# A change to a kernel

A Trainium2 kernel in raw Bass. Each change is traced through the code before it is run; then its result is given, and at the end why.

## The inputs

From the reference program:

~~~python
D_MODEL = 2048
BATCH = 1
SEQ = 512
DEPTH = 1
HEAD_DIM = D_MODEL // 16
N_HEADS_MOBA = 6
N_HEADS_FOX = 6
N_HEADS_MEM = 4
W_MOBA = N_HEADS_MOBA * HEAD_DIM
W_FOX = N_HEADS_FOX * HEAD_DIM
W_MEM = N_HEADS_MEM * HEAD_DIM
MIX_WIDTH = W_MOBA + W_FOX + W_MEM
IN_WIDTH = 4 * W_MOBA + 4 * W_FOX + N_HEADS_FOX + 2 * W_MEM
N_MEM = 256
MOBA_BLOCK = 256
MOBA_TOPK = 3
MOBA_Q_CHUNK = 16
FOX_Q_BLOCK = 128
T5_BUCKETS = 32
T5_MAX_DIST = 128
EPS = 1e-6
NEG = -1e30
kernel_name = "hybrid_moba_fox_memory_parallel_heads"
_drawn_inputs = setup_inputs
def setup_inputs(seed: int = 0) -> dict:
    key = jax.random.key(seed)
    ks = jax.random.split(key, 11)
    f32 = jnp.float32
    x = jax.random.normal(ks[0], (BATCH, SEQ, D_MODEL), f32)
    mem = jax.random.normal(ks[1], (BATCH, N_MEM, D_MODEL), f32)
    w_in = jax.random.normal(ks[2], (DEPTH, D_MODEL, IN_WIDTH), f32) * D_MODEL ** -0.5
    b_forget = 2.0 + 0.5 * jax.random.normal(ks[3], (DEPTH, N_HEADS_FOX), f32)
    w_mem_kv = jax.random.normal(ks[4], (DEPTH, D_MODEL, 2 * W_MEM), f32) * D_MODEL ** -0.5
    w_out = jax.random.normal(ks[5], (DEPTH, MIX_WIDTH, D_MODEL), f32) * MIX_WIDTH ** -0.5
    g_pre = 1.0 + 0.1 * jax.random.normal(ks[6], (DEPTH, D_MODEL), f32)
    g_post = 1.0 + 0.1 * jax.random.normal(ks[7], (DEPTH, D_MODEL), f32)
    g_mem = 1.0 + 0.1 * jax.random.normal(ks[8], (DEPTH, D_MODEL), f32)
    rel_bias = 0.5 * jax.random.normal(ks[9], (N_HEADS_MOBA, T5_BUCKETS), f32)
    return {"x": x, "mem": mem, "w_in": w_in, "b_forget": b_forget, "w_mem_kv": w_mem_kv,
            "w_out": w_out, "g_pre": g_pre, "g_post": g_post, "g_mem": g_mem,
            "rel_bias": rel_bias}
def setup_inputs(seed=0):
    import zlib
    import numpy as np
    out = dict(_drawn_inputs(seed))
    spreads = {}
    factors = {'g_mem': 2.897}
    for name, (base, spread) in spreads.items():
        noise = np.random.default_rng([zlib.crc32(name.encode()), seed]).standard_normal(out[name].shape)
        drawn = base * np.exp(spread * noise) if base else spread * noise
        out[name] = jnp.asarray(drawn.astype(out[name].dtype))
    for name, factor in factors.items():
        out[name] = (out[name] * factor).astype(out[name].dtype)
    return out
~~~

## The kernel

This version passes the check below. Parts that the changes do not touch are left out, as marked.

~~~python
import math
from contextlib import ExitStack
import numpy as np
import concourse.bass as bass
from concourse import mybir
F32 = mybir.dt.float32
F32R = mybir.dt.float32r
BF16 = mybir.dt.bfloat16
ALU = mybir.AluOpType
ACTF = mybir.ActivationFunctionType
AX_X = mybir.AxisListType.X
P = 128
D = 2048
S = 512
T2 = S // 2
KT = D // P
KH = KT // 2
QB = S // P
NMEM = 256
MB = NMEM // P
DH = 128
NA, NB, NM = 6, 6, 4
# ... lines 23 to 39 left out
STRIPS_MEM = 2 * NM
# ... lines 41 to 50 left out
TOK_A, TOK_B, TOK_C, TOK_D, TOK_E, TOK_F, TOK_G = range(7)
R11, R21, R22, R12 = range(4)
WHOLE = {TOK_A: 0, TOK_D: 1, TOK_F: 2}
LATE = {TOK_B: 0, TOK_C: 1, TOK_E: 2, TOK_G: 3}
Y_PART = {TOK_A: (0, 0), TOK_B: (0, 0), TOK_D: (1, 0), TOK_E: (0, 1), TOK_F: (1, 1), TOK_G: (1, 0)}
Y_ORDER = [TOK_A, TOK_D, TOK_B, TOK_C, TOK_E, TOK_G, TOK_F]
LATE_ORDER = [TOK_B, TOK_C, TOK_E, TOK_G]
PIECE_OF = {TOK_A: R11, TOK_D: R12, TOK_G: R22}
SUM_OF = {TOK_B: 0, TOK_C: 1, TOK_E: 2, TOK_F: 3}
SUM_USER = [TOK_B, TOK_C, TOK_E, TOK_F]
DRAM_SUM = {TOK_B: ((1, 0), (1, 1)), TOK_C: (None, (0, 0)), TOK_E: ((0, 0), (1, 0)), TOK_F: (None, (0, 1))}
# ... lines 62 to 73 stand in the diff
def quarters_of(p):
    return [n for n in range(len(SUM_QUARTERS)) if 2 + 3 * n // 4 == p]
def operand(p, i):
# ... lines 77 to 79 left out
OUT_PRODUCTS = [(0, TOK_A), (0, TOK_D), (1, TOK_A)] + [
    (g, i) for g in range(OUT_GROUPS) for i in (TOK_B, TOK_C, TOK_E, TOK_F) + ((TOK_D,) if g else ()) + (TOK_G,)]
STEPS = [(g, i, j) for g, i in OUT_PRODUCTS for j in ((0, 2, 3, 1) if (g, i) == (0, TOK_D) else range(SUBS))]
STEP_OF = {step: n for n, step in enumerate(STEPS)}
# ... lines 84 to 128 left out
def build(nc, x, mem, w_in, b_forget, w_mem_kv, w_out, g_pre, g_post, g_mem, rel_bias, buckets, out):
    ctx = ExitStack()
    with ctx:
# ... lines 132 to 151 left out
        vT, vT_at = place("vT", [P, S], F32)
# ... lines 153 to 171 left out
        stage, _ = place("stage", [P, 4, D], F32, at=ws_at)
        parts_f32, _ = place("parts_f32", [P, 4, KH, 2, T2], F32, at=late_at)
        pT_mem, _ = place("pT_mem", [P, 2, MB, S], F32R, at=pT_at)
        kmv, kmv_at = place("kmv", [P, 4 * NM, NMEM], F32R, at=pT_at + 4 * 2 * MB * S)
        waste, _ = place("waste", [P, D], BF16, at=kmv_at + 4 * 8 * NMEM)
        waste_mem, _ = place("waste_mem", [P, D], BF16, at=kmv_at + 4 * 12 * NMEM)
        rstd_mem, _ = place("rstd_mem", [P, NMEM], F32, at=sm_at)
        rstd_diag, _ = place("rstd_diag", [P, MB, P], F32, at=sm_at + 4 * NMEM)
        k_mem, _ = place("k_mem", [P, NMEM], F32, at=bias_low_at)
        gain_rows, _ = place("gain_rows", [KT, 2, P], F32, at=bias_low_at + 4 * NMEM)
# ... lines 182 to 191 left out
        gpost, _ = place("gpost", [P, D], F32, at=gate_at)
        o_sb = [place("o_sb0", [P, QB, 2, S], F32, at=pT_at)[0], place("o_sb1", [P, QB, 2, S], F32, at=tok_at)[0]]
        xres = [place(f"xres{s}", [P, D], F32, at=at)[0]
                for s, at in enumerate([late_at + 4 * D * n for n in (2, 3, 0, 1)])]
# ... lines 196 to 198 left out
            both = both_parts(i)
            return both[:, :, 0], both[:, :, 1]
        def token_f32(i):
# ... lines 202 to 207 stand in the diff
            return p >= NM
        def merge_count(p, i):
            return 3 * (p - NM) + [TOK_D, TOK_F, TOK_G].index(i) + 1
        def pb(name):
            return ctx.enter_context(nc.psum_tensor(name, [P, S], F32))
        d_ps = [pb("d_ps0"), pb("d_ps1")]
        c_ps = pb("c_ps")
        e_ps = pb("e_ps")
# ... lines 216 to 219 left out
        v_mem_ps = [c_ps, e_ps]
# ... lines 221 to 238 left out
        gain_rows_landed = sem("gain_rows_landed")
        mem_landed = [[sem(f"mem_landed{t}{h}") for h in range(2)] for t in range(MB)]
# ... lines 241 to 257 left out
        used = sem("used")
        mem_free = sem("mem_free")
# ... lines 260 to 266 left out
        late_f32 = sem("late_f32")
# ... lines 268 to 274 left out
        rstd_spread = sem("rstd_spread")
        k_taken = sem("k_taken")
# ... lines 277 to 299 left out
        k_hi = sem("k_hi")
# ... lines 301 to 338 left out
        def token_tile(t):
            return mem[0, P * t:P * (t + 1), :] if t < MB else x[0, P * (t - MB):P * (t - MB + 1), :]
# ... lines 341 to 373 left out
        def product_done(engine, g, i, b):
            if b == 0:
                engine.wait_ge(half_done, OUT_PRODUCTS.index((g, i)) + 1)
            else:
                engine.wait_ge(used, product_end(g, i))
# ... lines 379 to 385 left out
        def _(sp):
            def load_tile(t):
                if t == 4:
                    sp.wait_ge(bank_turned, 8)
                    sp.wait_ge(squares_done, 1)
# ... lines 391 to 401 stand in the diff
                    sp.wait_ge(lo_done, out_operand(STEPS[before - PIECES]) + 1)
                elif before >= MEM_PIECES:
                    p, j = divmod(before - MEM_PIECES, 4)
                    if j == R22:
                        sp.wait_ge(lo_done, operand(p, TOK_G) + 1)
                    else:
                        sp.wait_ge(sum_done, 4 * p + (4 if j == R12 else 3))
                elif before >= 0:
                    sp.wait_ge(lo_done, before + 1)
                sp.dma_start(raw_tile(m).rearrange("p (k n) -> p k n", n=src.shape[-1]), src
                             ).then_inc(raw_landed[m % RAW], 16)
            for t in range(STRIPS_MEM):
# ... lines 414 to 419 left out
                if t == 2:
                    sp.dma_start(relT[0:BUCKETS], rel_bias.rearrange("h b -> b h"),
                                 allow_slow_non_contiguous=True).then_inc(rel_landed, 16)
                    sp.dma_start(hot[:], buckets).then_inc(rel_landed, 16)
                    sp.dma_start(bfor[:], b_forget.rearrange("a h -> h a"),
                                 allow_slow_non_contiguous=True).then_inc(forget_landed, 16)
                    sp.dma_start(wf_raw[:], w_in_v[:, :, COL_F:COL_F + NB]).then_inc(forget_landed, 16)
            def store_y(head):
                sp.wait_ge(y_raw, head.hh + 1)
                sp.dma_start(y_dram[P * head.y_tile:P * (head.y_tile + 1), :], ybuf[:]).then_inc(y_stored, 16)
            def load_bias(head):
                a = head.a
                if a > 0:
                    sp.wait_ge(negmax_ready, head.scores)
# ... lines 434 to 437 left out
                sp.dma_start(bias[:], src).then_inc(bias_landed, 16)
            def copy_quarter(n):
                g, i, j = SUM_QUARTERS[n]
                if n > 1:
                    sp.wait_ge(sum_added, 16 * (n - 1))
                src = sum_dram[g, CHAINED[i]] if i in CHAINED else w_out_block(g, *DRAM_SUM[i][0])
                sp.dma_start(rows_of(sum_dram[g, i], j), rows_of(src, j)).then_inc(sum_copied[n % 2], 16)
            for p in range(PAIRS):
# ... lines 446 to 456 left out
                if p == NM + 1:
                    sp.wait_ge(f_scan, 1)
                    sp.dma_start(negc_dram, fbuf[:, 1, :]).then_inc(negc_stored, 16)
                    sp.wait_ge(negc_stored, 16)
# ... lines 461 to 465 left out
                if p == 0:
                    sp.wait_ge(table_copied, 2)
                    sp.dma_start(table_dram, table[:]).then_inc(table_stored, 16)
                if p == 1:
                    sp.wait_ge(table_stored, 16)
# ... lines 471 to 473 left out
                if p == NM:
                    sp.wait_ge(toep_stored, 16)
            store_y(ABHead(NAB - 2))
            def load_steps(first, end):
                for n in range(first, end):
                    g, i, j = STEPS[n]
                    if i in SUM_OF and j == 0:
                        sp.wait_ge(sum_added, 16 * (SUM_QUARTERS.index((g, i, SUBS - 1)) + 1))
                    load(PIECES + n, rows_of(out_block(g, i), j).rearrange("(e p) n -> p e n", p=P))
            def load_y(i):
                k, t = Y_PART[i]
                sp.wait_ge(used, operand(last_pair, i) + 1)
# ... lines 486 to 488 left out
            sp.wait_ge(y_stored, 16 * (NH - 1))
# ... lines 490 to 501 left out
            def load_x(s):
                sp.dma_start(xres[s][:], x[0, P * s:P * (s + 1), :]).then_inc(xres_landed[s], 16)
            sp.wait_ge(used, product_end(1, TOK_B))
# ... lines 505 to 507 left out
            sp.wait_ge(used, product_end(1, TOK_C))
# ... lines 509 to 511 left out
            for n, s in enumerate((2, 3, 0, 1)):
                for j in range(OCH):
                    sp.wait_ge(final_done, OCH * n + j + 1)
                    sp.dma_start(out[0, P * s:P * (s + 1), S * j:S * (j + 1)], result_tile(s, j)
                                 ).then_inc(out_stored, 16)
            sp.wait_ge(out_stored, 16 * OCH * QB)
        @block.tensor
        def _(pe):
            def three(dst, lhs, rhs, start, stop):
                pe.matmul(dst, lhs[0], rhs[0], start=start, stop=False, skip_group_check=True)
                pe.matmul(dst, lhs[1], rhs[0], start=False, stop=False, skip_group_check=True)
                return pe.matmul(dst, lhs[0], rhs[1], start=False, stop=stop, skip_group_check=True)
# ... lines 524 to 531 stand in the diff
                    for k in range(KH):
# ... lines 533 to 539 stand in the diff
                        between()
            def product(p, i):
                bank = {TOK_B: e_ps, TOK_F: e_ps, TOK_D: c_ps}.get(i, d_ps[p % 2])
                if i == TOK_A and p >= 2:
                    second_taken(pe, p - 2)
                if i == TOK_B and p == 0:
                    pe.wait_ge(v_ready, NM)
                if i == TOK_B and p >= 1:
# ... lines 548 to 574 left out
                last.then_inc(used, 1)
            def turn_tiles(pair, half):
                for b in range(4 * half, 4 * half + 4):
                    n = 8 * pair + b
                    if b % 4 == 0:
                        for i in range(2):
                            if pair == 0:
                                pe.wait_ge(mem_landed[i][half], 16)
# ... lines 583 to 588 left out
                    for j in range(2):
                        kt = 2 * b + j
# ... lines 591 to 594 left out
            def turn_v_mem(m):
                pe.wait_ge(mem_free, NM + m + 1)
                if m > 1:
                    pe.wait_ge(v_ready, m - 1)
                for b in range(MB):
                    last = pe.transpose(v_mem_ps[m % 2][:, P * b:P * (b + 1)], vT[:, P * b:P * (b + 1)], ident[:])
                last.then_inc(v_turned, 1)
# ... lines 602 to 648 left out
            def prob_times_v(head):
                pe.wait_ge(pt_ready, head.pt + (2 if head.memory else 3))
                pe.wait_ge(v_ready, head.v + 1)
                bank = pt_ps[0]
                nb = MB if head.memory else QB
                for hl_v, hl_p in ((0, 0), (1, 0), (0, 1)):
                    for kb in range(nb):
                        first = 0 if head.memory else P * kb
                        if head.memory:
                            v = kmv[:, 2 * NM + 2 * head.m + hl_v, P * kb:P * (kb + 1)]
                        else:
                            v = kv[:, S * (2 + hl_v) + P * kb:S * (2 + hl_v) + P * (kb + 1)]
                        last = pe.matmul(bank[:, first:S], v, pT[:, hl_p, kb, first:S] if not head.memory else
                                         pT_mem[:, hl_p, kb, first:S],
                                         start=(hl_v, hl_p, kb) == (0, 0, 0), stop=(hl_p == 1 and kb == nb - 1),
                                         skip_group_check=True)
                last.then_inc(pv_done, 1)
# ... lines 666 to 671 stand in the diff
            pe.wait_ge(pool_consts, 1)
            for i in range(WARM_UP):
                pe.matmul(mem_ps[i % 4][:], waste[:, 0:P], waste[:, 0:S], start=True, stop=True)
            pe.wait_ge(pool_consts, 4)
            pe.wait_ge(gain_rows_landed, 32)
            for i in range(2):
                pe.transpose(d_ps[0][:, KT * i:KT * (i + 1)], gain_rows[:, i], ident[0:KT, 0:KT]
                             ).then_inc(gain_turned, 1)
# ... lines 680 to 691 stand in the diff
            pe.wait_ge(gain_copied, 1)
            for t in range(STRIPS_MEM):
                strip(t, lambda: between(t))
                if t == 3:
                    make_tables()
                if t == NM + 1:
                    pe.wait_ge(table_copied, 2)
                if t > NM:
                    turn_v_mem(t - 1 - NM)
            pe.wait_ge(bank_taken, TURNS - 3)
            pe.wait_ge(wf_ready, 1)
            def forget_gates(which, i, cols, first=False, final=False):
                halves = token_operand(i)
                for k in range(KH):
                    for h in range(2):
                        last = pe.matmul(f_ps[0:38, cols], wf[:, which, k], halves[h][:, k], start=first and k + h == 0,
                                         stop=final and k == KH - 1 and h == 1, skip_group_check=True)
# ... lines 709 to 717 stand in the diff
                head = head_before(p)
                if head is None:
                    return
# ... lines 721 to 730 stand in the diff
                        scores(head, (0, 1))
                    if i == 4:
# ... lines 733 to 743 left out
            for p in range(PAIRS):
                for i in range(PRODUCTS):
                    product(p, i)
                    if p == 0 and i == TOK_D:
                        pe.wait_ge(late_ready, LATE_ORDER.index(TOK_E) + 1)
                        forget_gates(2, TOK_E, slice(T2, S), final=True).then_inc(f_done, 1)
                    attention(p, i)
            def out_passes(g, i, j, b, bank):
                w = out_slot((g, i, j)).rearrange("p h (e n) -> p h e n", e=2)
                hi, lo = token_operand(i)
                cols = slice(P * b, P * (b + 1))
# ... lines 755 to 780 left out
            for n, (g, i, j) in enumerate(STEPS):
                bank = {TOK_D: out_c, TOK_B: out_e, TOK_F: out_e}.get(i, out_d[g])
# ... lines 783 to 792 left out
                if n == 1:
                    for b in range(2):
                        before_block(g, i, b)
                        for k in range(2):
# ... lines 797 to 799 left out
                            if b == 1:
                                last.then_inc(used, 1)
# ... lines 802 to 814 left out
                last.then_inc(used, 1)
# ... lines 816 to 834 left out
        def _(act):
            def hi(n, dst, src):
                act.activation(dst, src, ACTF.Copy).then_inc(hi_done, 1)
            def hi_mem(n):
                act.wait_ge(raw_landed[n % RAW], 16 * (n // RAW + 1))
                if n >= RING:
                    act.wait_ge(used, n - RING + 1)
                hi(n, ring[:, n % RING, 0], raw_tile(n))
# ... lines 843 to 866 left out
            def squares(t):
                if t >= MB:
                    act.wait_ge(stage_landed[t - MB], 16)
                    act.wait_ge(squares_done, t - 1)
                act.activation(waste[:], stage[:, t % 4], ACTF.Square, accum_out=sq[:, t:t + 1]
                               ).then_inc(squares_done, 1)
            def root(count, col, n=1, source=squares_done):
                act.wait_ge(source, count)
                act.activation(stat[:, 1, col:col + n], sq[:, col:col + n], ACTF.Sqrt, scale=1.0 / D, bias=eps[:]
                               ).then_inc(root_done, 1)
            def hi_memory(b0, b1):
                for b in range(b0, b1):
                    act.wait_ge(bank_turned, b + 1)
                    for j in range(2):
                        kt = 2 * b + j
                        last = act.activation(mem_tile(0, kt), turn_ps(0, b)[:, T2 * j:T2 * (j + 1)],
                                              ACTF.Copy, scale=gains[:, 0, kt:kt + 1])
                    last.then_inc(bank_hi, 1)
            def take_tokens(pair, half):
                for b in range(4 * half, 4 * half + 4):
                    act.wait_ge(bank_turned, 8 * pair + b + 1)
                    for j in range(2):
                        kt = 2 * b + j
# ... lines 890 to 903 left out
            def hi_late(i):
                if i == TOK_B:
                    act.wait_ge(used, MEM_PIECES)
                    act.wait_ge(bank_taken, TURNS)
                if i == TOK_G:
                    act.wait_ge(late_f32, 1)
                act.activation(late[:, LATE[i], :, 0], token_f32(i), ACTF.Copy).then_inc(late_hi, 1)
            def take_product(p, i):
                if i in (TOK_A, TOK_B, TOK_C):
                    act.wait_ge(used, operand(p, i) + 1)
                cols = slice(0, S if packed(p) else T2)
                parts = slice(0, 2 if packed(p) else 1)
                if i == TOK_A:
                    if p > 0:
                        first_taken(act, p - 1, 0)
                    act.activation(c_ps[:, cols], d_ps[p % 2][:, cols], ACTF.Copy, scale=-1.0).then_inc(c_seeded, 1)
                if i == TOK_B:
                    if p > 0:
                        late_half_taken(p - 1)
                    act.activation(five[:, parts], halves(e_ps)[:, parts], ACTF.Copy, scale=-1.0).then_inc(five_taken, 1)
                if i == TOK_C:
# ... lines 925 to 928 left out
                    act.activation(one_six[:, parts], halves(d_ps[p % 2])[:, parts], ACTF.Copy).then_inc(six_taken, 1)
# ... lines 930 to 934 left out
            def low_half(p, i):
                act.wait_ge(used, operand(p, i) + 1)
# ... lines 937 to 940 left out
                bank = {TOK_D: c_ps, TOK_F: e_ps, TOK_G: d_ps[p % 2]}[i]
                act.activation(one_six[:, int(i == TOK_F)], bank[:, T2:S], ACTF.Copy).then_inc(low_taken, 1)
            def first_strip(p, i):
                half, bank = (0, c_ps) if i == TOK_D else (1, e_ps)
                cols = slice(T2 * half, T2 * (half + 1))
# ... lines 946 to 949 left out
                else:
                    act.wait_ge(used, operand(p, i) + 1)
# ... lines 952 to 954 left out
                act.activation(q[:, 0, cols], bank[:, 0:T2], ACTF.Copy, scale=SCALE).then_inc(q_hi, 1)
            def second_strip(p, i):
                late = i == TOK_E
                cols = slice(T2, S) if late else slice(0, T2)
# ... lines 959 to 961 left out
                else:
                    if packed(p):
                        act.wait_ge(merged, merge_count(p, TOK_G))
                    else:
                        act.wait_ge(used, operand(p, i) + 1)
                    src = d_ps[p % 2][:, 0:T2]
                if p >= NM and (p - NM) % 2 == 0:
                    if late:
                        act.wait_ge(scores_done, ABHead((p - NM) // 2).scores)
                    act.activation(kv[:, cols], src, ACTF.Copy).then_inc(k_hi, 1)
# ... lines 972 to 975 left out
                act.activation(gate[:, cols], src, ACTF.Tanh, scale=0.5).then_inc(gate_tanh, 1)
            def hi_v(count, dst, src):
                act.wait_ge(v_turned, count + 1)
                act.activation(dst, src, ACTF.Copy).then_inc(v_hi, 1)
            def hi_v_mem(m):
                hi_v(m, kmv[:, 2 * NM + 2 * m], v_mem_ps[m % 2][:, 0:NMEM])
            def exps(head, i):
                act.wait_ge(negmax_ready, head.scores + i + 1)
                if head.memory:
# ... lines 985 to 988 left out
                    for qb in (2 * i, 2 * i + 1):
                        cols = slice(NMEM * (qb % 2), NMEM * (qb % 2 + 1))
# ... lines 991 to 997 left out
            def normalise(head, pair):
                act.wait_ge(rinv_ready, 2 * head.hh + pair + 1)
                for qb in (2 * pair, 2 * pair + 1):
                    if head.memory:
                        part_ = prob[:, pair, NMEM * (qb % 2):NMEM * (qb % 2 + 1)]
                    else:
                        part_ = prob[:, qb % 2, 0:P * (qb + 1)]
                    act.activation(part_, part_, ACTF.Copy, scale=rinv[:, qb:qb + 1]).then_inc(prob_ready, 1)
            def hi_pt(head, g):
                act.wait_ge(pt_turned, head.pt + g + 1)
                for src, kbs, qs in turned(g, head.memory):
                    last = act.activation(turned_p(head.memory)[:, 0, kbs, qs],
# ... lines 1010 to 1058 stand in the diff
                    act.activation(wf[:, 0, :, 0:NB], wf_raw[:, 0:KH], ACTF.Copy, scale=-1.0)
# ... lines 1060 to 1069 stand in the diff
                if i in (TOK_D, TOK_F, TOK_G) and packed(p):
                    low_half(p, i)
                if i in (TOK_D, TOK_F):
# ... lines 1073 to 1075 left out
            def after_operand(p, i):
# ... lines 1077 to 1082 left out
                if p == 0 and i == TOK_E:
                    act.wait_ge(f_done, 1)
                    act.activation(fbuf[:, 1], f_ps[32:32 + NB, :], ACTF.Copy).then_inc(f_low, 1)
                if p == 0 and i == TOK_G:
                    act.wait_ge(f_neg, 1)
                    act.activation(fbuf[:, 1], fbuf[:, 2], ACTF.Exp).then_inc(f_exp, 1)
                head = head_before(p)
                if head is not None and head.memory:
                    if i == 1:
                        exps(head, 0)
                        exps(head, 1)
# ... lines 1094 to 1100 stand in the diff
                    if i == 2:
                        exps(head, 0)
                        exps(head, 1)
# ... lines 1104 to 1139 left out
            def square(g, i, b):
# ... lines 1141 to 1153 left out
                act.activation(waste_o[:], src, ACTF.Square, accum_out=part[:, s, n:n + 1]).then_inc(part_done, 1)
            def out_taken(g, i):
                if i == TOK_A:
# ... lines 1157 to 1160 left out
                    for b in range(2):
                        product_done(act, g, i, b)
                        act.activation(out_c[b][:], out_d[g][b][:], ACTF.Copy, scale=-1.0).then_inc(out_seeded, 1)
                if i == TOK_B:
# ... lines 1165 to 1168 left out
                    for b in range(2):
                        product_done(act, g, i, b)
                        act.activation(out_five[:, b], out_e[b][:], ACTF.Copy, scale=-1.0).then_inc(out_five_taken, 1)
                if i == TOK_C:
                    if g > 0:
                        act.wait_ge(out_less_six, 2 * g)
                    for b in range(2):
                        product_done(act, g, i, b)
                        act.activation(out_six[:, b], out_d[g][b][:], ACTF.Copy).then_inc(out_six_taken, 1)
# ... lines 1178 to 1223 left out
        def _(dve):
            steps = [0]
            def chain(ins):
                steps[0] += 1
                ins.then_inc(stat_step, 1)
                dve.wait_ge(stat_step, steps[0])
            def minus(dst, a_, hi_):
                return dve.tensor_tensor(dst, a_, hi_.bitcast(F32), ALU.subtract)
            def lo_mem(n):
                dve.wait_ge(hi_done, n + 1)
                minus(ring[:, n % RING, 1], raw_tile(n), ring[:, n % RING, 0]).then_inc(lo_done, 1)
            def add_weights(p, i):
                if i not in SUM_OF:
                    return
                s = SUM_OF[i]
                for j in {0: (R21, R22), 1: (R11,), 2: (R11, R21), 3: (R12,)}[s]:
                    m = piece(p, j)
                    dve.wait_ge(raw_landed[m % RAW], 16 * (m // RAW + 1))
                before = 4 * p + s - SUMS
                if before >= 0:
                    dve.wait_ge(lo_done, operand(before // 4, SUM_USER[before % 4]) + 1)
                if s == 1:
                    dve.wait_ge(sum_done, 4 * p + 1)
                elif s == 3:
                    dve.wait_ge(sum_done, 4 * p + 2)
                elif s == 0 and p > 0:
                    dve.wait_ge(sum_done, 4 * p)
                one, two = {0: (raw_tile(piece(p, R21)), raw_tile(piece(p, R22))),
                            1: (sum_tile(p, 0), raw_tile(piece(p, R11))),
                            2: (raw_tile(piece(p, R11)), raw_tile(piece(p, R21))),
                            3: (sum_tile(p, 1), raw_tile(piece(p, R12)))}[s]
                dve.tensor_tensor(sum_tile(p, s), one, two, ALU.add).then_inc(sum_done, 1)
            def lo_operand(p, i):
                n = operand(p, i)
                dve.wait_ge(hi_done, n + 1)
                src = sum_tile(p, SUM_OF[i]) if i in SUM_OF else raw_tile(piece(p, PIECE_OF[i]))
                minus(ring[:, n % RING, 1], src, ring[:, n % RING, 0]).then_inc(lo_done, 1)
            def lo_out(step):
                dve.wait_ge(hi_done, out_operand(step) + 1)
                slot = out_slot(step)
                minus(slot[:, 1], raw_tile(out_piece(step)), slot[:, 0]).then_inc(lo_done, 1)
            def rstd(count, col, meanwhile=lambda: None, n=1):
                c = slice(col, col + n)
                dve.tensor_scalar(stat[:, 0, c], sq[:, c], 1.0 / D, EPS, ALU.mult, ALU.add)
                meanwhile()
                dve.wait_ge(root_done, count)
                chain(dve.reciprocal(stat[:, 2, c], stat[:, 1, c]))
                if n == 1:
                    chain(dve.scalar_tensor_tensor(out=stat[:, 3, c], in0=stat[:, 2, c], scalar=stat[:, 2, c],
                                                   in1=stat[:, 0, c], op0=ALU.mult, op1=ALU.mult))
                else:
                    chain(dve.tensor_tensor(stat[:, 3, c], stat[:, 2, c], stat[:, 2, c], ALU.mult))
                    chain(dve.tensor_tensor(stat[:, 3, c], stat[:, 3, c], stat[:, 0, c], ALU.mult))
                chain(dve.tensor_scalar(stat[:, 3, c], stat[:, 3, c], -0.5, 1.5, ALU.mult, ALU.add))
                chain(dve.tensor_tensor(stat[:, 4, c], stat[:, 2, c], stat[:, 3, c], ALU.mult))
            def scale_tile(t):
                dve.wait_ge(squares_done, t)
                rstd(t, t)
                one = stage[:, t % 4]
                dve.tensor_scalar(one, one, stat[:, 4, t:t + 1], None, ALU.mult).then_inc(tile_scaled, 1)
            def lo_memory(b0, b1):
                for b in range(b0, b1):
                    dve.wait_ge(bank_hi, b + 1)
                    for j in range(2):
                        kt = 2 * b + j
                        last = dve.scalar_tensor_tensor(
                            out=mem_tile(1, kt), in0=turn_ps(0, b)[:, T2 * j:T2 * (j + 1)],
                            scalar=gains[:, 0, kt:kt + 1], in1=mem_tile(0, kt).bitcast(F32),
                            op0=ALU.mult, op1=ALU.subtract)
                    last.then_inc(bank_taken, 1)
            def take_tokens(pair, half):
# ... lines 1295 to 1300 stand in the diff
                        k = kt % KH
                        src = turn_ps(pair, b)[:, T2 * j:T2 * (j + 1)]
                        g, g_neg = gains[:, 1, kt:kt + 1], gains_neg[:, kt:kt + 1]
                        def scaled(dst, by, other, op):
                            return dve.scalar_tensor_tensor(out=dst, in0=src, scalar=by, in1=other, op0=ALU.mult, op1=op)
                        if (pair, half) != (2, 0):
                            i, by = {(1, 0): (TOK_A, g_neg), (1, 1): (TOK_D, g), (2, 1): (TOK_F, g)}[(pair, half)]
                            last = scaled(tok[:, WHOLE[i], k, 1], by, tok[:, WHOLE[i], k, 0].bitcast(F32), ALU.subtract)
# ... lines 1309 to 1314 left out
            def lo_late(i):
                dve.wait_ge(late_hi, LATE_ORDER.index(i) + 1)
                minus(late[:, LATE[i], :, 1], token_f32(i), late[:, LATE[i], :, 0]).then_inc(late_ready, 1)
            def gated(head):
# ... lines 1319 to 1322 left out
                bank = pt_ps[0]
                dve.scalar_tensor_tensor(out=ybuf[:], in0=bank[:], scalar=0.5, in1=gate[:], op0=ALU.mult,
                                         op1=ALU.mult).then_inc(y_raw, 1)
            def take_product(p, i):
# ... lines 1327 to 1332 left out
                if i == TOK_E:
                    dve.wait_ge(used, operand(p, i) + 1)
# ... lines 1335 to 1340 left out
            def merge(p, i):
                dve.wait_ge(low_taken, merge_count(p, i))
                bank = {TOK_D: c_ps, TOK_F: e_ps, TOK_G: d_ps[p % 2]}[i]
# ... lines 1344 to 1351 left out
            def first_strip(p, i):
# ... lines 1353 to 1355 left out
                half, bank = (0, c_ps) if i == TOK_D else (1, e_ps)
                cols = slice(T2 * half, T2 * (half + 1))
                dve.wait_ge(q_hi, 2 * head.hh + half + 1)
                dve.scalar_tensor_tensor(out=q[:, 1, cols], in0=bank[:, 0:T2], scalar=SCALE, in1=q[:, 0, cols].bitcast(F32),
                                         op0=ALU.mult, op1=ALU.subtract).then_inc(q_ready, 1)
            def second_strip(p, i):
                late = i == TOK_E
                cols = slice(T2, S) if late else slice(0, T2)
                low_cols = slice(S + cols.start, S + cols.stop)
                src = five[:, 0] if late else d_ps[p % 2][:, 0:T2]
                if p >= NM and (p - NM) % 2 == 0:
                    head = ABHead((p - NM) // 2)
                    count = 2 * head.a + (1 if late else 2)
                    dve.wait_ge(k_hi, NM + count)
                    minus(kv[:, low_cols], src, kv[:, cols]).then_inc(k_ready, 1)
# ... lines 1371 to 1374 left out
                dve.scalar_tensor_tensor(out=gate[:, cols], in0=gate[:, cols], scalar=1.0, in1=src, op0=ALU.add,
                                         op1=ALU.mult).then_inc(gate_ready, 1)
            def copy_v_mem(t):
# ... lines 1378 to 1384 stand in the diff
            def lo_v_mem(m):
                lo_v(m, kmv[:, 2 * NM + 2 * m + 1], v_mem_ps[m % 2][:, 0:NMEM], kmv[:, 2 * NM + 2 * m])
            def row_max(head, i):
                dve.wait_ge(scores_done, head.scores + i + 1)
                if head.memory:
                    two = slice(2 * i, 2 * i + 2)
# ... lines 1391 to 1393 left out
                    dve.tensor_scalar(negmax[:, two], rowmax[:, two], -1.0, None, ALU.mult).then_inc(negmax_ready, 1)
# ... lines 1395 to 1411 left out
            def lo_pt(head, g):
                dve.wait_ge(pt_hi, head.pt + g + 1)
                for src, kbs, qs in turned(g, head.memory):
                    last = minus(turned_p(head.memory)[:, 1, kbs, qs], turned_bank(g, head.memory)[:, src].rearrange(
                        "p (k t) -> p k t", k=kbs.stop - kbs.start), turned_p(head.memory)[:, 0, kbs, qs])
                last.then_inc(pt_ready, 1)
            dve.memset(relT[BUCKETS:BUCKETS + 1, :], 1.0).then_inc(mask_row_ready, 1)
            dve.wait_ge(gain_turned, 2)
# ... lines 1420 to 1471 stand in the diff
                    dve.wait_ge(forget_landed, 32)
                    dve.tensor_tensor(wf_sum[:], wf_raw[:, 0:KH], wf_raw[:, KH:KT], ALU.add).then_inc(wf_cleared, 1)
                if t == 5:
                    dve.wait_ge(wf_hi, 1)
                    dve.wait_ge(wf_cleared, 2)
                    dve.scalar_tensor_tensor(out=wf[:, 0, :, 32:32 + NB], in0=wf_raw[:, 0:KH], scalar=-1.0,
                                             in1=wf[:, 0, :, 0:NB].bitcast(F32), op0=ALU.mult, op1=ALU.subtract)
                    minus(wf[:, 1, :, 32:32 + NB], wf_raw[:, KH:KT], wf[:, 1, :, 0:NB])
# ... lines 1480 to 1491 stand in the diff
                last = len(SERIES) + 3
                if n > last:
                    return
                dve.wait_ge(f_series, n + 1)
                if n == 0:
                    dve.tensor_tensor(e, e, p, ALU.mult).then_inc(f_series, 1)
                elif n == 1:
                    dve.tensor_tensor(s2, e, e, ALU.mult).then_inc(f_series, 1)
                elif n == 2:
                    dve.tensor_scalar(p, s2, SERIES[0], None, ALU.mult).then_inc(f_series, 1)
# ... lines 1502 to 1507 left out
                else:
                    dve.wait_ge(f_pool, 4)
                    dve.tensor_tensor(z, p, z, ALU.subtract).then_inc(f_parts, 1)
# ... lines 1511 to 1521 left out
            def after_operand(p, i):
# ... lines 1523 to 1545 left out
                if head is not None and head.memory:
                    if i == 0:
                        row_max(head, 0)
                        row_max(head, 1)
# ... lines 1550 to 1556 stand in the diff
                        gated(head)
                elif head is not None and p == head.pair_g:
                    if i == 1:
# ... lines 1560 to 1587 left out
            def add_y(i, one, two, op):
                dve.tensor_tensor(token_f32(i), token_f32(one), token_f32(two), op).then_inc(y_sum, 1)
            def last_gated():
                dve.wait_ge(pv_done, NH)
                dve.wait_ge(gate_ready, 2 * NH)
                dve.wait_ge(used, OPERANDS)
# ... lines 1594 to 1597 left out
            def y_work(n):
# ... lines 1599 to 1607 left out
                if n == 6:
                    dve.wait_ge(y_landed[TOK_B], 16)
# ... lines 1610 to 1616 left out
                if n == 9:
                    dve.wait_ge(y_sum, 2)
                    lo_y(TOK_B, 5).then_inc(y_ready, 1)
# ... lines 1620 to 1622 left out
                if n == 11:
                    dve.wait_ge(y_sum, 3)
                    lo_y(TOK_C, 6).then_inc(y_ready, 1)
# ... lines 1626 to 1633 left out
            def gain(g, i, b):
# ... lines 1635 to 1641 left out
                dve.tensor_tensor(o, src, gpost[:, S * n:S * (n + 1)], ALU.mult).then_inc(o_gained, 1)
# ... lines 1643 to 1695 left out
        def _(pool):
# ... lines 1697 to 1707 left out
            def chain(ins):
                steps[0] += 1
                ins.then_inc(f_pool, 1)
                pool.wait_ge(f_pool, steps[0])
# ... lines 1712 to 1759 left out
~~~

## The check

Each version is built for the chip and then run in the instruction-level simulator with its race detector on. The run must end, and the outputs must be finite and agree with the reference within bounds. A version can fail by a data race, a semaphore race, a deadlock, NaN or inf, wrong values, a read of memory that it has not written, or a refusal by the build. The simulator fills memory that was never written with NaN and refuses most reads of bytes that still belong to an earlier tile. The race detector takes semaphore waits and drains, with what follows from them, as order. Queue order serves between TensorE's matmuls and transposes, except in the row-tile case below; on another engine it does not order a compute instruction's write after an earlier compute instruction's read, whatever the distance. It also counts as data races, when nothing orders them, two engines on one PSUM bank and 32-partition quadrant, reads included; two matmuls from different row tiles of one tiling mode into one bank and quadrant; and two Pool instructions in which different Q7 cores both read or both write the same 16 partitions, the cores being counted from each operand's start partition. A wait on an engine's compute instruction covers its earlier compute instructions. Most reads of SBUF or PSUM bytes last written under another tensor's name are refused, padding included.

## Change 1, to the kernel above

~~~diff
--- before.py
+++ after.py
@@ -62,12 +62,14 @@
 CHAINED = {TOK_C: TOK_B, TOK_F: TOK_C}
 SUM_QUARTERS = [(g, i, j) for i in (TOK_B, TOK_E, TOK_C, TOK_F) for g in (0, 1) for j in range(4)]
 LOAD_DURING = {1: 2, 2: 3, 3: 4, 4: 5}
-SQUARE_DURING = {0: 2, 1: 3, 2: 4, 3: 5}
-SCALE_DURING = {1: 2, 2: 3, 3: 4, 4: 5}
+SQUARE_DURING = LOAD_DURING
+SCALE_DURING = LOAD_DURING
+KEYS_DURING = {2: (0,), 3: (1, 2), 4: (3,)}
 TURN_DURING = {3: (1, 0), 4: (1, 1), 5: (2, 0), 6: (2, 1)}
 TURNS = 8 * TILES // 2
 WARM_UP = 12
-KEEP_WARM = 14
+KEEP_WARM = 4
+BETWEEN_HALVES = 10
 SERIES = [1.0 / (2 * k + 1) for k in range(8, 0, -1)]
 LOW_AT = [P * i * (i + 1) // 2 for i in range(QB - 1)]
 MASK_PARTS = QB + QB - 2
@@ -202,6 +204,9 @@
             return parts_f32[:, LATE[i], :, 1] if i in LATE else whole_f32[:, WHOLE[i], :, 1]
         def mem_tile(part, kt):
             return late[:, 2 * part + kt // KH, kt % KH, 0]
+        def mem_strip(t):
+            half = t // 2 % 2
+            return d_ps[t % 2][:, NMEM * half:NMEM * (half + 1)]
         def halves(bank):
             return bank[:].rearrange("p (h t) -> p h t", h=2)
         def packed(p):
@@ -391,11 +396,10 @@
                 if t == 5:
                     sp.wait_ge(mem_squared, 1)
                 sp.dma_start(stage[:, t % 4], token_tile(t)).then_inc(stage_landed[t - MB], 16)
-            for i, g in enumerate((g_mem, g_pre)):
-                sp.dma_start(gain_rows[:, i], g.rearrange("a (k p) -> (a k) p", p=P)).then_inc(gain_rows_landed, 16)
             def load_memory(half):
                 cols = slice(D // 2 * half, D // 2 * (half + 1))
-                sp.dma_start(stage[:, 1, cols], token_tile(1)[:, cols]).then_inc(mem_landed[1][half], 16)
+                for i in range(MB):
+                    sp.dma_start(stage[:, i, cols], token_tile(i)[:, cols]).then_inc(mem_landed[i][half], 16)
             def load(m, src):
                 before = m - RAW
                 if before >= PIECES:
@@ -524,8 +528,8 @@
             def weights(n):
                 return ring[:, n % RING].rearrange("p h (k m) -> p h k m", m=P)
             def strip(t, between):
-                if t >= 2:
-                    pe.wait_ge(mem_free, t - 1)
+                if t >= 4:
+                    pe.wait_ge(mem_free, t - 3)
                 for half in range(2):
                     pe.wait_ge(lo_done, 2 * t + half + 1)
                     w = weights(2 * t + half)
@@ -533,7 +537,7 @@
                         kt = KH * half + k
                         if t == 0 and k % 2 == 0:
                             pe.wait_ge(bank_taken, kt // 2 + 1)
-                        last = three(d_ps[t % 2][:, 0:NMEM], (w[:, 0, k], w[:, 1, k]), (mem_tile(0, kt), mem_tile(1, kt)),
+                        last = three(mem_strip(t), (w[:, 0, k], w[:, 1, k]), (mem_tile(0, kt), mem_tile(1, kt)),
                                      kt == 0, kt == KT - 1)
                     last.then_inc(used, 1)
                     if half == 0:
@@ -666,6 +670,7 @@
             def make_tables():
                 pe.wait_ge(mask_row_ready, 1)
                 pe.wait_ge(rel_landed, 32)
+                pe.wait_ge(mem_free, 1)
                 for bank, lo_, hi_ in table_banks:
                     pe.matmul(bank[0:NA, 0:hi_ - lo_], relT[:], hot[:, lo_:hi_], start=True, stop=True
                               ).then_inc(table_made, 1)
@@ -680,12 +685,14 @@
             for i in range(KEEP_WARM):
                 pe.matmul(mem_ps[i % 4][:], waste[:, 0:P], waste[:, 0:S], start=True, stop=True)
             turn_tiles(0, 0)
+            for i in range(BETWEEN_HALVES):
+                pe.matmul(v_mem_ps[i % 2][:], waste[:, 0:P], waste[:, 0:S], start=True, stop=True)
             turn_tiles(0, 1)
             def spread_rstd():
                 pe.wait_ge(diag_ready, MB)
                 pe.matmul(c_ps[:, 0:NMEM], ones[:], rstd_diag[:], start=True, stop=True).then_inc(rstd_spread, 1)
             def between(t):
-                if t == 1:
+                if t == 2:
                     spread_rstd()
                 if t in TURN_DURING:
                     turn_tiles(*TURN_DURING[t])
@@ -709,9 +716,9 @@
                 return last
             forget_gates(0, TOK_A, slice(0, T2), first=True)
             forget_gates(1, TOK_D, slice(0, T2))
-            turn_v_mem(NM - 1)
             pe.wait_ge(bank_taken, TURNS)
             forget_gates(3, TOK_F, slice(T2, S))
+            turn_v_mem(NM - 1)
             pe.wait_ge(v_ready, NM - 1)
             pe.matmul(c_ps[:], tok[:, 0, 0, 0, 0:P], tok[:, 0, 0], start=True, stop=True)
             def attention(p, i):
@@ -721,10 +728,10 @@
                 if head.memory:
                     if i == 0:
                         scores(head, range(QB))
-                    if i == 4:
+                    if i == 3:
                         turn_probs(head, 0)
                         turn_probs(head, 1)
-                    if i == 6:
+                    if i == 5:
                         prob_times_v(head)
                 elif p == head.pair_g:
                     if i == 1:
@@ -1010,49 +1017,51 @@
                                           turned_bank(g, head.memory)[:, src].rearrange(
                                               "p (k t) -> p k t", k=kbs.stop - kbs.start), ACTF.Copy)
                 last.then_inc(pt_hi, 1)
-            for half in range(2):
-                cols = slice(D // 2 * half, D // 2 * (half + 1))
-                act.dma_start(stage[:, 0, cols], token_tile(0)[:, cols]).then_inc(mem_landed[0][half], 16)
+            for i, g in enumerate((g_mem, g_pre)):
+                act.dma_start(gain_rows[:, i], g.rearrange("a (k p) -> (a k) p", p=P)).then_inc(gain_rows_landed, 16)
             act.wait_ge(pool_consts, 2)
             act.activation(stat[:, 1, 0:1], eps[:], ACTF.Sqrt)
             act.wait_ge(gain_copied, 1)
             hi_memory(0, 2)
             hi_mem(0)
-            hi_memory(2, 4)
+            hi_memory(2, 6)
             hi_mem(1)
-            hi_memory(4, 8)
+            hi_memory(6, 8)
             for t in range(STRIPS_MEM):
                 def hi_next(half):
                     if t + 1 < STRIPS_MEM:
                         hi_mem(2 * (t + 1) + half)
                     else:
                         hi_operand(0, half)
-                if t != 1:
-                    hi_next(0)
+                hi_next(0)
+                if t == 1:
+                    for half in range(2):
+                        act.wait_ge(mem_landed[0][half], 16)
+                    squares(0)
+                if t == STRIPS_MEM - 1:
+                    hi_v_mem(1)
+                    hi_v_mem(2)
+                    hi_late(TOK_B)
                 hi_next(1)
-                if 1 <= t <= NM:
-                    act.wait_ge(mem_free, t)
-                    act.activation(kmv[:, 2 * (t - 1)], k_mem[:], ACTF.Copy).then_inc(k_hi, 1)
+                for m in KEYS_DURING.get(t, ()):
+                    act.wait_ge(mem_free, m + 1)
+                    act.activation(kmv[:, 2 * m], k_mem[:], ACTF.Copy).then_inc(k_hi, 1)
                 if t == NM + 1:
                     for i, (bank, lo_, hi_) in enumerate(table_banks):
                         act.wait_ge(table_made, i + 1)
                         act.activation(table[:, lo_:hi_], bank[0:NA, 0:hi_ - lo_], ACTF.Copy).then_inc(table_copied, 1)
-                if t == 0:
-                    for half in range(2):
-                        act.wait_ge(mem_landed[0][half], 16)
-                    squares(0)
+                if t == 1:
                     act.wait_ge(mem_squared, 1)
                     root(1, 0, MB)
-                    hi_mem(4)
-                if t >= 6:
-                    hi_v_mem(t - 6)
+                if t == 6:
+                    hi_v_mem(0)
+                if t in SQUARE_DURING:
+                    squares(SQUARE_DURING[t])
+                    root(SQUARE_DURING[t], SQUARE_DURING[t])
                 if t in TURN_DURING:
                     if t == 3:
                         act.wait_ge(gain_negated, 1)
                     take_tokens(*TURN_DURING[t])
-                if t in SQUARE_DURING:
-                    squares(SQUARE_DURING[t])
-                    root(SQUARE_DURING[t], SQUARE_DURING[t])
                 if t == 5:
                     act.wait_ge(forget_landed, 32)
                     act.wait_ge(wf_cleared, 2)
@@ -1060,10 +1069,8 @@
                     act.activation(wf[:, 1, :, 0:NB], wf_raw[:, KH:KT], ACTF.Copy)
                     act.activation(wf[:, 2, :, 0:NB], wf_raw[:, 0:KH], ACTF.Copy)
                     act.activation(wf[:, 3, :, 0:NB], wf_sum[:], ACTF.Copy).then_inc(wf_hi, 1)
-            hi_late(TOK_B)
-            hi_v_mem(2)
+            hi_v_mem(3)
             hi_operand(0, 2)
-            hi_v_mem(3)
             hi_late(TOK_C)
             def before_operand(p, i):
                 take_product(p, i)
@@ -1094,7 +1101,7 @@
                     if i == 2:
                         normalise(head, 0)
                         normalise(head, 1)
-                    if i == 4:
+                    if i == 3:
                         hi_pt(head, 0)
                         hi_pt(head, 1)
                 elif head is not None and p == head.pair_g:
@@ -1295,6 +1302,7 @@
                 for b in range(4 * half, 4 * half + 4):
                     if (pair, half) == (2, 1) and b == 4 * half + 2:
                         copy_v_mem(STRIPS_MEM - 2)
+                        lo_v_mem(1)
                     dve.wait_ge(bank_hi, 8 * pair + b + 1)
                     for j in range(2):
                         kt = 2 * b + j
@@ -1378,7 +1386,7 @@
                 dve.wait_ge(used, 2 * t + 2)
                 if t > NM:
                     dve.wait_ge(v_turned, t - NM)
-                dve.tensor_tensor(vT[:, 0:NMEM], d_ps[t % 2][:, 0:NMEM], rstd_mem[:], ALU.mult).then_inc(mem_free, 1)
+                dve.tensor_tensor(vT[:, 0:NMEM], mem_strip(t), rstd_mem[:], ALU.mult).then_inc(mem_free, 1)
             def lo_v(count, lo_, src, hi_):
                 dve.wait_ge(v_hi, count + 1)
                 minus(lo_, src, hi_).then_inc(v_ready, 1)
@@ -1420,52 +1428,53 @@
             dve.tensor_copy(gains[:].rearrange("p g k -> p (g k)"), d_ps[0][:, 0:2 * KT]).then_inc(gain_copied, 1)
             lo_memory(0, 2)
             lo_mem(0)
-            lo_memory(2, 4)
+            lo_memory(2, 6)
             lo_mem(1)
-            lo_memory(4, 8)
+            lo_memory(6, 8)
             dve.wait_ge(gain_copied, 1)
             dve.tensor_scalar(gains_neg[:], gains[:, 1], -1.0, None, ALU.mult).then_inc(gain_negated, 1)
             def lo_next(t, half):
-                if t + 1 < STRIPS_MEM:
-                    lo_mem(2 * (t + 1) + half)
-                else:
-                    add_weights(0, half + 1)
-                    lo_operand(0, half)
-            for t in range(STRIPS_MEM):
-                if t > 0:
-                    lo_next(t, 0)
+                lo_mem(2 * (t + 1) + half)
+            def take_keys(m):
+                dve.wait_ge(used, 2 * m + 2)
+                if m > 0:
+                    dve.wait_ge(k_taken, m)
+                dve.tensor_tensor(k_mem[:], mem_strip(m), rstd_mem[:], ALU.mult).then_inc(mem_free, 1)
+            def lo_keys(m):
+                dve.wait_ge(k_hi, m + 1)
+                minus(kmv[:, 2 * m + 1], k_mem[:], kmv[:, 2 * m]).then_inc(k_taken, 1)
+            for t in range(STRIPS_MEM - 1):
+                keys = KEYS_DURING.get(t, ())
+                lo_next(t, 0)
                 if t == 1:
-                    dve.wait_ge(rstd_spread, 1)
-                    chain(dve.tensor_copy(rstd_mem[:], c_ps[:, 0:NMEM]))
-                if 1 <= t <= NM:
-                    dve.wait_ge(used, 2 * t)
-                    if t > 1:
-                        dve.wait_ge(k_taken, t - 1)
-                    dve.tensor_tensor(k_mem[:], d_ps[(t - 1) % 2][:, 0:NMEM], rstd_mem[:], ALU.mult
-                                      ).then_inc(mem_free, 1)
-                if t in SCALE_DURING:
-                    scale_tile(SCALE_DURING[t])
-                if NM < t < STRIPS_MEM - 1:
-                    copy_v_mem(t - 1)
-                if t > 0:
-                    lo_next(t, 1)
-                if 1 <= t <= NM:
-                    dve.wait_ge(k_hi, t)
-                    minus(kmv[:, 2 * (t - 1) + 1], k_mem[:], kmv[:, 2 * (t - 1)]).then_inc(k_taken, 1)
-                if t >= 6:
-                    lo_v_mem(t - 6)
-                if t == 0:
-                    lo_next(t, 0)
                     for half in range(2):
                         dve.wait_ge(mem_landed[1][half], 16)
                     dve.tensor_tensor_reduce(waste_mem[:], stage[:, 1], stage[:, 1], 1.0, 0.0, ALU.mult, ALU.add,
                                              sq[:, 1:2]).then_inc(mem_squared, 1)
                     dve.wait_ge(mem_squared, 1)
                     dve.wait_ge(squares_done, 1)
-                    rstd(1, 0, lambda: lo_next(0, 1), MB)
+                    rstd(1, 0, lambda: lo_next(1, 1), MB)
                     for i in range(MB):
                         dve.tensor_scalar(rstd_diag[:, i], ident[:], stat[:, 4, i:i + 1], None, ALU.mult
                                           ).then_inc(diag_ready, 1)
+                if t == 2:
+                    dve.wait_ge(rstd_spread, 1)
+                    chain(dve.tensor_copy(rstd_mem[:], c_ps[:, 0:NMEM]))
+                if keys:
+                    take_keys(keys[0])
+                if t in SCALE_DURING:
+                    scale_tile(SCALE_DURING[t])
+                if t > NM:
+                    copy_v_mem(t - 1)
+                if t != 1:
+                    lo_next(t, 1)
+                if keys:
+                    lo_keys(keys[0])
+                for m in keys[1:]:
+                    take_keys(m)
+                    lo_keys(m)
+                if t == 6:
+                    lo_v_mem(0)
                 if t in TURN_DURING:
                     take_tokens(*TURN_DURING[t])
                 if t == 4:
@@ -1480,13 +1489,17 @@
                     minus(wf[:, 2, :, 32:32 + NB], wf_raw[:, 0:KH], wf[:, 2, :, 0:NB])
                     minus(wf[:, 3, :, 32:32 + NB], wf_sum[:], wf[:, 3, :, 0:NB]).then_inc(wf_ready, 1)
             copy_v_mem(STRIPS_MEM - 1)
+            lo_v_mem(2)
+            add_weights(0, 1)
+            lo_operand(0, 0)
             dve.wait_ge(bank_taken, TURNS)
             lo_late(TOK_B)
-            lo_v_mem(2)
+            lo_operand(0, 1)
+            lo_v_mem(3)
+            add_weights(0, 2)
+            lo_late(TOK_C)
             lo_operand(0, 2)
             dve.tensor_tensor(token_f32(TOK_G), token_f32(TOK_G), token_f32(TOK_C), ALU.subtract).then_inc(late_f32, 1)
-            lo_v_mem(3)
-            lo_late(TOK_C)
             def forget_series(n):
                 z, e, s2, p = fbuf[:, 0], fbuf[:, 1], fbuf[:, 2], fbuf[:, 3]
                 last = len(SERIES) + 3
@@ -1550,7 +1563,7 @@
                     if i == 2:
                         invert(head, 0)
                         invert(head, 1)
-                    if i == 4:
+                    if i == 3:
                         lo_pt(head, 0)
                         lo_pt(head, 1)
                     if i == 6:
~~~

### Trace

1. The hunks in order.
   - Tables: `SQUARE_DURING` and `SCALE_DURING` become `LOAD_DURING`. `KEYS_DURING` is new. `KEEP_WARM` goes from 14 to 4, and `BETWEEN_HALVES = 10` is new.
   - `mem_strip(t)`: half `t // 2 % 2` of `d_ps[t % 2]`.
   - SP: loads both memory tiles into `stage`, with `mem_landed[i][half]`. The gain rows move to the ACT queue.
   - `strip`: waits `mem_free` from t = 4 with count t-3, and writes `mem_strip(t)`.
   - `make_tables`: gains a wait `mem_free >= 1`.
   - PE: ten matmuls into `v_mem_ps` (c_ps, e_ps) between the turn halves. `spread_rstd` moves to t == 2, and `turn_v_mem(NM - 1)` moves after the `forget_gates` of TOK_F.
   - PE attention: memory heads one or two operands earlier.
   - ACT: `hi_memory` regrouped, squares, roots and key copies rescheduled, v copies moved, `hi_pt` at i == 3.
   - DVE: `lo_v_mem(1)` inside `take_tokens`, `copy_v_mem` reads `mem_strip(t)`, `take_keys`/`lo_keys` are new, the prologue tail is reordered, and `lo_pt` is at i == 3.

2. Loads. `mem_landed[i][half]` gets 16 from one SP DMA each. PE waits for it per tile and half in `turn_tiles`, ACT for tile 0 before `squares(0)`, and DVE for tile 1 before the reduce. `gain_rows_landed` still reaches 32 from the two ACT DMAs, and PE waits for 32. Both gain DMAs share that semaphore, but only their full sum is waited for, so partial increments do no harm. This place is sound.

3. Does the new `root`/`rstd` order hang?
   - ACT at t = 0 does hi 2 and 3. At t = 1 it does hi 4, `squares(0)` (squares_done 1), hi 5, waits `mem_squared` 1, `root(1, 0, MB)` (root_done 1), `squares(2)`, then `root(2, 2)` (root_done 2).
   - DVE at t = 0 does lo 2 and 3. At t = 1 it does lo 4, the reduce (mem_squared 1), waits squares_done 1, runs `rstd(1, 0, ...)` with lo 5 as its `meanwhile`, waits root_done 1, makes the diagonals (diag_ready 2), then `scale_tile(2)` with root_done 2.
   - ACT waits on nothing that DVE does later. `t != 1` keeps lo 5 from being issued twice. No cycle shows here.

4. Spread and first key.
   - PE runs strip 2's first half after `lo_done >= 5`, then calls `between()`, so `spread_rstd` waits diag_ready 2 and writes c_ps.
   - DVE at t = 2 does lo 6, waits rstd_spread 1, copies c_ps to `rstd_mem` through `chain`, then calls `take_keys(0)`.
   - No wait in PE's path up to the spread needs that key, so there is no hang. `make_tables` with `mem_free >= 1` is ordered after the c_ps copy, since `take_keys(0)` follows it on DVE.

5. Which banks do the strips occupy? `pb` gives [P, S] F32, which is 512 fp32 or 2 KiB, exactly one bank.
   - Strip 0: d_ps[0] columns 0:256. Strip 1: d_ps[1] columns 0:256.
   - Strip 2: d_ps[0] columns 256:512. Strip 3: d_ps[1] columns 256:512.
   - Strip 4: d_ps[0] columns 0:256 again, and so on to strip 7 in d_ps[1] columns 256:512.
   
   The bytes of strips 0 and 2 differ, but they lie in one bank and on all four quadrants.

6. Does strip 2's `start=True` spoil strip 0? It clears written-bits of bank d_ps[0], not data. Strip 0's group of 16 k-tiles ended before strip 2 starts, on one in-order PE queue, so nothing of strip 0 is accumulated afterwards. The values stand.

7. Is the read of strip 0 ordered against strip 2's writes?
   - The read is `dve.tensor_tensor(k_mem[:], mem_strip(0), rstd_mem[:], ...)`, after `used >= 2` and rstd_spread 1.
   - `rstd_spread` comes from a PE matmul after strip 2's first half, so that half (used 5) precedes the read.
   - Strip 2's second half follows `between()` on PE. Its printed wait is `pe.wait_ge(lo_done, 2 * t + half + 1)` = 6. The sixth `lo_done` is lo_mem(5), issued by DVE at t = 1 as the `meanwhile` of `rstd`, before the diagonals and therefore before the spread. It is met already when PE reaches it.
   - The `mem_free` wait in `strip` does not apply, as `t >= 4` is false for t = 2. TURN_DURING has no key 2, so `between(2)` adds no turn wait.
   - So PE streams 24 matmuls into d_ps[0] columns 256:512 while DVE copies c_ps and then reads d_ps[0] columns 0:256.

8. Could the read be forced after all of strip 2? That would need `used >= 6` ahead of `take_keys(0)`. DVE waits for used 2, and for hi_done 7 through lo_mem(6), where ACT's `hi_mem(6)` waits `used >= 6 - RING + 1`. That equals 6 only for RING = 1. RING's value is left out, but `hi_mem(1)` stands in ACT order before `hi_memory(6, 8)`. With RING = 1 it would wait for used 1, which strip 0 gives only after `lo_done >= 1` and, at k = 6 of its first half, `bank_taken >= 4`; that one is reachable. However, the second half of a strip waits on a lo which needs its own slot free, so RING = 1 would serialise every half: `hi_mem(5)` would then wait for used 5, while PE's second half waits lo 5, and DVE's root would wait on ACT behind hi 5. Used 5 needs only strip 2's first half, though hi 5 is strip 2's second half, whose predecessor is used 5; `squares(0)` precedes hi 5, but `root` follows it, and lo 6 would wait for used 6. That case alone would order the read; the `ring[:, n % RING]` indexing shows a ring of more than one slot. For any RING of 2 or more the order is missing.

9. Correction to step 8: a single case should not carry the point, so the later trips are tested.
   - `take_keys(1)` reads d_ps[1] 0:256 at DVE t = 3, after lo_mem(8), with used 4. Strip 3's second half writes d_ps[1] 256:512 after lo_done 8, which is lo_mem(7) from DVE t = 2. `take_keys(1)` has no link to it.
   - `take_keys(2)` reads d_ps[0] 256:512 after used 6. Strip 4 writes d_ps[0] 0:256 after `mem_free >= 1` and lo_done 9, which is lo_mem(8), issued before `take_keys(1)` and `take_keys(2)`. Neither covers the third read, so strip 4's first half is loose against it as well.
   
   That one does not depend on RING in the write-after-read direction. The read-after-write direction would need used 9, which nothing before `take_keys(2)` asks for, since lo_mem(9) is strip 4's own weights.

10. What does the hardware say? The Trainium skill's page "PSUM — Partial Sum Buffer" states that a TensorE write and a VectorE read of the same bank and quadrant collide even on disjoint columns, and asks for guarding by bank rather than by address. The removed wait (`t >= 2`, count t-1) kept strip t off a bank whose earlier strip was unread. The new one guards only columns.

11. The remaining places.
   - The ten `BETWEEN_HALVES` matmuls write c_ps and e_ps. Whether `turn_ps(0, b)` uses those banks is left out.
   - `k_mem` reuse is closed by `dve.wait_ge(k_taken, m)`, with `lo_keys` behind `k_hi`.
   - `hi_v_mem(0)` writes kmv index 8, which overlays `waste`, only at t = 6, after ACT's last square at t = 4.
   - The attention shifts move PE, ACT and DVE together; parts of their waits are left out.

12. Weighing. Liveness and values hold where printed. Several unordered pairs of a DVE read and PE matmuls on one bank are present on every schedule, first d_ps[0] between `take_keys(0)` and strip 2's second half, then `take_keys(2)` against strip 4. The forecast is a PSUM bank race reported by the detector.

Verdict before the run: it fails with a data race (chance of passing: 4 in 100).

### Result

The version failed with a data race.

~~~text
PsumBankConflict: PSUM bank conflict (core 0): DVE READ(d_ps0) and the earlier PE WRITE(d_ps0) both use PSUM bank 0, partitions 0-31, and nothing orders them: the earlier instruction is PE instruction #205 and engine DVE is only synchronized with PE instructions through #181.
Prior Instruction I-905 :  PE Matmult out=[dt.float32@d_ps0_set+256:[[512, 128], [1, 256]]] in=[dt.float32r@late_50_set+15872:[[16384, 128], [1, 256]], dt.float32r@ring_52_set+4992:[[6144, 128], [1, 128]]] start_tensor_calc=False stop_tensor_calc=True tile_size=(128, 128) tile_position=(0, 0)  update:S[used]++1
Current Instruction I-8866 : DVE TensorTensor wait:S[used]>=2 out=[dt.float32@k_mem_90_set:[[256, 128], [1, 256]]] in=[dt.float32@d_ps0_set:[[512, 128], [1, 256]], dt.float32@rstd_mem_88_set:[[256, 128], [1, 256]]] op=AluOpType.mult  update:S[mem_free]++1
~~~

## Trying a fix

Steps 7 and 9 found it: I-8866 is `take_keys(0)` reading `d_ps0` after `used` 2; I-905 is strip 2's second half, PE #205, beyond #181. The fix has the key reads follow both bank strips, and strip 4 follow key 2. Step 3 missed ACT's `mem_free` 3 wait blocking `squares(4)`, hence `scale_tile(4)`.

~~~diff
--- before.py
+++ after.py
@@ -530,5 +530,5 @@
             def strip(t, between):
                 if t >= 4:
-                    pe.wait_ge(mem_free, t - 3)
+                    pe.wait_ge(mem_free, t - 1)
                 for half in range(2):
                     pe.wait_ge(lo_done, 2 * t + half + 1)
@@ -1044,7 +1044,4 @@
                     hi_late(TOK_B)
                 hi_next(1)
-                for m in KEYS_DURING.get(t, ()):
-                    act.wait_ge(mem_free, m + 1)
-                    act.activation(kmv[:, 2 * m], k_mem[:], ACTF.Copy).then_inc(k_hi, 1)
                 if t == NM + 1:
                     for i, (bank, lo_, hi_) in enumerate(table_banks):
@@ -1059,4 +1056,7 @@
                     squares(SQUARE_DURING[t])
                     root(SQUARE_DURING[t], SQUARE_DURING[t])
+                for m in KEYS_DURING.get(t, ()):
+                    act.wait_ge(mem_free, m + 1)
+                    act.activation(kmv[:, 2 * m], k_mem[:], ACTF.Copy).then_inc(k_hi, 1)
                 if t in TURN_DURING:
                     if t == 3:
@@ -1437,5 +1437,5 @@
                 lo_mem(2 * (t + 1) + half)
             def take_keys(m):
-                dve.wait_ge(used, 2 * m + 2)
+                dve.wait_ge(used, 2 * (m | 2) + 2)
                 if m > 0:
                     dve.wait_ge(k_taken, m)
~~~

Keys 0 and 2 wait for `used` 6, keys 1 and 3 for 8; strips 4 to 7 wait for `mem_free` 3 to 6, so every bank is quiet when read. Strips 2 and 3 need `lo_done` through 8 and, between their halves, `diag_ready` 2 and `tile_scaled` 2, all issued before `take_keys(1)`, so no new cycle shows. With `squares(4)` ahead of the key copies, `scale_tile(4)` can proceed. The risk is a further fault in the left-out lines or the reordered tail, which the early stop hid. Chance of passing: 77 in 100.

The patched version failed with a data race.

~~~text
RaceCondition: Single-core race (core 0)
READ(parts_f32_83) without proper synchronization with prior op WRITE(late_50) which is DVE instruction #145, but this READ is only synchronized with DVE instructions through #144.
Prior Instruction I-9043 : DVE TensorTensor wait:S[late_hi]>=2 out=[dt.float32r@late_50_set+4352:[[16384, 128], [512, 8], [1, 256]]] in=[dt.float32@parts_f32_83_set+4352:[[16384, 128], [512, 8], [1, 256]], dt.float32@late_50_set+4096:[[16384, 128], [512, 8], [1, 256]]] op=AluOpType.subtract  update:S[late_ready]++1
Current Instruction I-9046 : DVE TensorTensor out=[dt.float32@parts_f32_83_set+12544:[[16384, 128], [512, 8], [1, 256]]] in=[dt.float32@parts_f32_83_set+12544:[[16384, 128], [512, 8], [1, 256]], dt.float32@parts_f32_83_set+4352:[[16384, 128], [512, 8], [1, 256]]] op=AluOpType.subtract  update:S[late_f32]++1
~~~

### A second try, on top of the first

The run shows the bank fault is gone and another one that it hid now shows. I-9043 is `lo_late(TOK_C)`. By the message's offsets, it writes `late_50` from 4352, the very bytes it reads as `parts_f32_83` from 4352, so the low part replaces `token_f32(TOK_C)`. I-9046, the TOK_G subtraction, reads these bytes next. It is synchronized with DVE only through #144, while the write is #145. Waiting would order the pair, yet G would then subtract C's low part, a wrong value. Change 1 set this off by moving `lo_late(TOK_C)` ahead of the subtraction, which the passing kernel ran first. The repair puts the subtraction back in front, and waits for its `late_f32`, since the overwrite follows a DVE read. `lo_late(TOK_B)` already preceded the subtraction and feeds no later printed sum.

~~~diff
--- before.py
+++ after.py
@@ -1498,7 +1498,8 @@
             lo_v_mem(3)
             add_weights(0, 2)
+            dve.tensor_tensor(token_f32(TOK_G), token_f32(TOK_G), token_f32(TOK_C), ALU.subtract).then_inc(late_f32, 1)
+            dve.wait_ge(late_f32, 1)
             lo_late(TOK_C)
             lo_operand(0, 2)
-            dve.tensor_tensor(token_f32(TOK_G), token_f32(TOK_G), token_f32(TOK_C), ALU.subtract).then_inc(late_f32, 1)
             def forget_series(n):
                 z, e, s2, p = fbuf[:, 0], fbuf[:, 1], fbuf[:, 2], fbuf[:, 3]
~~~

The subtraction again reads the full C, after `bank_taken` reached `TURNS`, and its completion is waited for before the low part overwrites C. The new wait depends only on the preceding DVE instruction, so it cannot hang. `hi_late(TOK_G)` still waits for `late_f32` 1. The prologue has now run up to its tail. What remains is the earlier attention of the memory heads, whose bank waits are partly left out and could hold a third fault. Chance of passing: 80 in 100.

The patched version passed the check.

The run confirms that the patched version passes; it was not run on a chip. The patch cures both reported faults. It gives up the overlap of the key reads with other strips in the same bank; keys 0 and 2 now follow strip 2. Strips 2 and 3 still start without a wait for a key read. No run tested alone the moved key copies on ACT, or the new wait for `late_f32`, which the kernel above does not print there.

## Why change 1 failed

The rule comes from the Trainium skill's page "PSUM — Partial Sum Buffer" and from the check: two engines on one bank and quadrant need an order, even on disjoint columns. Before the change, `if t >= 2` with the count `t - 1` supplied it. The new `if t >= 4` with `t - 3` followed the columns instead.

The second fault has another rule: a value overwritten in place must be read in full by every user first, and a wait after the overwrite orders the pair without restoring the value. Before the change, the subtraction stood ahead of `lo_late(TOK_C)`.

On a chip, an actual overlap raises `PSUM_COLLISION` and can corrupt the key read, by the skill page. Not run there.

The trace in hindsight. The forecast was right, and step 7 decided it: it named this read, bank and second half.

Step 1 is false in one place: "memory heads one or two operands earlier". The diff moves each by one operand: `i == 4` to `i == 3`, and `i == 6` to `i == 5`.

Step 8 rested on the left-out RING. The message settles it: a ring row of 6144 elements over 2 × 8 × 128 = 2048 per slot gives 3 slots, so lo 6 implies only `used` 4.

Step 9's further pairs, `take_keys(1)` against strip 3 and `take_keys(2)` against strip 4, are not in the message. The first follows from the code. The second would not be reached in the failing version, because DVE stops before it, at `scale_tile(4)`; so step 12 is false in counting it among the pairs "present on every schedule". The patched version orders both.

Step 12's "Liveness and values hold where printed" is false, and so is step 3's "ACT waits on nothing that DVE does later", which was traced only through t = 1. At t = 3, ACT waits for `mem_free` 3 before `squares(4)`, while DVE reaches `take_keys(2)` only after `scale_tile(4)`: by the printed lines a deadlock, which no run reported. The printed tail also gives TOK_G a wrong value, since `lo_late(TOK_C)` overwrites C before it is subtracted. Step 11 left the reordered tail unchecked.

To carry over. When a change packs two live matmul results into halves of one PSUM bank and relaxes the free-wait to match, check each engine read against PE writes to the other half: order is needed per bank and quadrant, not per column. When it also reorders in-place updates, check that every reader of the old value still comes first.
